# A change to a kernel

A Trainium2 kernel in Tile. Each change is traced through the code before it is run; then its result is given, and at the end why.

## The inputs

From the reference program:

~~~python
D_MODEL = 1024
BATCH = 1
SEQ = 2048
DEPTH = 1
EPS = 1e-6
N_HEADS_ATT = 8
N_KV_HEADS = 2
HEAD_DIM_ATT = 64
GROUP_SIZE = N_HEADS_ATT // N_KV_HEADS
WINDOW = 128
BLOCK = 128
N_HEADS_M = 4
HEAD_DIM_M = 128
CHUNK = 128
CONV_WIDTH = 3
ATT_Q = N_HEADS_ATT * HEAD_DIM_ATT
ATT_KV = N_KV_HEADS * HEAD_DIM_ATT
M_W = N_HEADS_M * HEAD_DIM_M
MIX_WIDTH = ATT_Q + M_W
N_GATES = 4 * N_HEADS_M
IN_SIZES = [ATT_Q, ATT_KV, ATT_KV, M_W, M_W, M_W, M_W, N_GATES]
IN_COLS = int(sum(IN_SIZES))
IN_SPLITS = [int(s) for s in np.cumsum(IN_SIZES)[:-1]]
D_FF = ((8 * D_MODEL // 3 + 255) // 256) * 256
N_MOD = 6
kernel_name = "hymba_style_attn_mlstm_encoder_layer"
_drawn_inputs = setup_inputs
def setup_inputs(seed: int = 0) -> dict:
    key = jax.random.key(seed)
    ks = jax.random.split(key, 20)
    nrm = lambda k, shape, scale: jax.random.normal(k, shape, jnp.float32) * scale
    gain = lambda k, shape: 1.0 + 0.02 * jax.random.normal(k, shape, jnp.float32)
    fb = jnp.linspace(3.0, 6.0, N_HEADS_M, dtype=jnp.float32)
    b_gates = jnp.concatenate([
        nrm(ks[8], (DEPTH, N_HEADS_M), 0.1),
        fb + nrm(ks[9], (DEPTH, N_HEADS_M), 0.1),
        nrm(ks[10], (DEPTH, N_HEADS_M), 0.1),
        fb + nrm(ks[11], (DEPTH, N_HEADS_M), 0.1),
    ], axis=-1)
    return {
        "x": nrm(ks[0], (BATCH, SEQ, D_MODEL), 1.0),
        "c": nrm(ks[1], (BATCH, D_MODEL), 1.0),
        "w_mod": nrm(ks[2], (DEPTH, D_MODEL, N_MOD * D_MODEL), D_MODEL ** -0.5),
        "b_mod": nrm(ks[3], (DEPTH, N_MOD * D_MODEL), 0.02),
        "g_norm1": gain(ks[4], (DEPTH, D_MODEL)),
        "w_in": nrm(ks[5], (DEPTH, D_MODEL, IN_COLS), D_MODEL ** -0.5),
        "conv_w": nrm(ks[6], (DEPTH, CONV_WIDTH, 2 * M_W), CONV_WIDTH ** -0.5),
        "conv_b": nrm(ks[7], (DEPTH, 2 * M_W), 0.02),
        "b_gates": b_gates,
        "sink": nrm(ks[12], (DEPTH, N_HEADS_ATT), 0.5),
        "g_attn_out": gain(ks[13], (DEPTH, ATT_Q)),
        "g_mlstm_out": gain(ks[14], (DEPTH, M_W)),
        "w_out": nrm(ks[15], (DEPTH, MIX_WIDTH, D_MODEL), MIX_WIDTH ** -0.5),
        "g_norm2": gain(ks[16], (DEPTH, D_MODEL)),
        "w_ffn_in": nrm(ks[17], (DEPTH, D_MODEL, 2 * D_FF), D_MODEL ** -0.5),
        "w_ffn_out": nrm(ks[18], (DEPTH, D_FF, D_MODEL), D_FF ** -0.5),
        "g_final": gain(ks[19], (D_MODEL,)),
    }
def setup_inputs(seed=0):
    import zlib
    import numpy as np
    out = dict(_drawn_inputs(seed))
    spreads = {}
    factors = {'g_norm1': 6.535,
     'conv_b': 200.0,
     'sink': 8.0,
     'g_attn_out': 63.798,
     'g_mlstm_out': 100.645,
     'g_norm2': 13.715,
     'g_final': 22.283}
    for name, (base, spread) in spreads.items():
        noise = np.random.default_rng([zlib.crc32(name.encode()), seed]).standard_normal(out[name].shape)
        drawn = base * np.exp(spread * noise) if base else spread * noise
        out[name] = __import__('jax').numpy.asarray(drawn.astype(out[name].dtype))
    for name, factor in factors.items():
        out[name] = (out[name] * factor).astype(out[name].dtype)
    return out
~~~

## The kernel

This version passes the check below. Parts that the changes do not touch are left out, as marked.

~~~python
import math
from collections import deque
from contextlib import ExitStack
from functools import partial
from itertools import chain, cycle
import concourse.bass as bass
import concourse.tile as tile
from concourse import mybir
from concourse.masks import make_identity
from concourse._compat import with_exitstack
F32 = mybir.dt.float32
F32R = mybir.dt.float32r
# ... lines 13 to 19 left out
P = 128
T = 2048
D = 1024
KT = D // P
# ... lines 24 to 26 left out
HA, KV, HD = 8, 2, 64
HM = 4
# ... lines 29 to 36 left out
):
# ... lines 38 to 44 left out
    pp = ctx.enter_context(tc.tile_pool(name="psum", bufs=2, space=PSUM))
# ... lines 46 to 51 left out
    vst_d = dp.tile([T, KV, 2, HD], F32, name="vst_d")
    vaug_d = dp.tile([T, HM, 129], F32, name="vaug_d")
    qk_d = dp.tile([2, HM, NB, P, 512], F32, name="qk_d")
    qst_d = dp.tile([HA, P, T], F32, name="qst_d")
    kst_d = dp.tile([KV, 2, P, T], F32, name="kst_d")
    mxa_d = dp.tile([NT, 512, P], F32, name="mxa_d")
    mxm_d = dp.tile([HM, NT, P, P], F32, name="mxm_d")
    og_d = dp.tile([NT, HM, P, P], F32, name="og_d")
    x1_d = dp.tile([T, D], F32, name="x1_d")
    bc_d = dp.tile([HM, NT, 4, P], F32, name="bc_d")
# ... lines 62 to 77 left out
    gml = cp.tile([P, HM], F32, name="gml")
    O_G1, O_BM, O_G2, O_CB, O_CW, O_GA, O_GM, N_A, N_B = 0, 8, 56, 64, 72, 96, 100, 56, 48
    def rsqrt(pl, v, n, d, tag, bufs=2):
# ... lines 81 to 102 left out
        while any(f is g for f in fill):
            pull()
    def split(src, hi, lo):
        act.activation(hi, src, AF.Copy)
        dve.tensor_tensor(lo, src, hi.bitcast(F32), SUB)
    xs, s2s = ExitStack(), ExitStack()
    hp = ctx.enter_context(tc.tile_pool(name="big", bufs=1, side="left"))
    def big(i, name, shape=(P, 2, 512), dt=F32R):
        return hp.tile(list(shape), dt, tag=f"big{i}", name=name)
    class Kt:
        def __init__(self, n, name):
            self.t = [[big(8 * n + 4 * z + i, name) for i in range(4)] for z in range(2)]
# ... lines 115 to 123 left out
    def scaled(xt, r, on_act=False):
        for i, t in enumerate(xt):
            if on_act:
                act.activation(t, t, AF.Copy, scale=r[:, i:i + 1])
            else:
                dve.tensor_scalar(t, t, r[:, i:i + 1], None, MUL)
    def turned(t, xt, k, tag, gs, shift):
# ... lines 131 to 134 left out
    def turn0(k, tag=None):
        ps = bank(tag or "bd"[k % 2], "trn")
        for i in range(4):
            pe.transpose(ps[:, i * P:(i + 1) * P], xts[0][i][:, k * P:(k + 1) * P], ident)
        return ps
    def kept0(k):
        return raw0[k // 2 - 1][:, k % 2]
    def operand0(k, ps, between=None):
        t = s1.tile([P, 512], F32, tag="ntmp", name="ntmp", bufs=2)
        for o in (hT[0](0, k), t):
            act.activation(o, kept0(k) if ps is None else ps, AF.Identity, bias=mod[:, 0, k:k + 1], scale=gs1[:, k:k + 1])
            if between:
                between()
                between = None
        return t
    def operand_low(k, t):
        dve.tensor_tensor(hT[0](1, k), t, hT[0](0, k).bitcast(F32), SUB)
    def turned_split(pl, xt, k, gs, shift, dst):
        t = pl.tile([P, 512], F32, tag="ntmp", name="ntmp", bufs=2)
        turned(t, xt, k, "bd"[k % 2], gs, shift)
# ... lines 155 to 157 left out
    def load_mod(m, z):
        r = []
        for k in range(0, KT, 2):
            w = big(wm_slots[0], "wmod", (P, 2, 512), F32)
# ... lines 162 to 200 left out
    def cols_steps(c0, cut=False):
# ... lines 202 to 209 left out
        act.activation(hi, r, AF.Copy)
# ... lines 211 to 244 left out
            f()
        if dues:
            if i % 3 == 2 and dues[0][0] <= 0:
                sp.dma_start(*dues.popleft()[1:])
            for r in dues:
                r[0] -= 1
    maskb = cp.tile([P, 2, P], F32, name="maskb")
    s1 = xs.enter_context(tc.tile_pool(name="sx", bufs=2, side="left", reuse_waits="tile"))
    with tc.tile_pool(name="sw", bufs=2, side="right", reuse_waits="tile") as sw:
        hand, pre = ExitStack(), ExitStack()
        others = {getattr(mybir.EngineType, e) for e in ("DVE", "Activation", "Pool", "SP")}
        hand.enter_context(tc.manual_schedule(engines={mybir.EngineType.PE}))
        pre.enter_context(tc.manual_schedule(engines=others))
        c8 = s1.tile([8, P], F32, name="c8", bufs=1)
        rows = [s1.tile([n, P], F32, name="rows", bufs=1) for n in (N_A, N_B)]
        sp.dma_start(c8, c.rearrange("o (a b) -> (o a) b", b=P))
        for src, o, n in ((g_norm1, O_G1, 8), (b_mod, O_BM, 48)):
            act.dma_start(rows[0][o:o + n, :], src.rearrange("o (a b) -> (o a) b", b=P))
        def load_x(n):
            r = [None] * 4
            for i in (0, 3, 1, 2) if n == 2 else range(4):
                t = (big(20 + 4 * n + i, "xt", (P, D), F32) if n in (1, 2) else
                     s1.tile([P, D], F32, tag="x4", name="xt", bufs=4))
                sp.dma_start(t, x[(4 * n + i) * P:(4 * n + i + 1) * P, :])
                r[i] = t
            return r
        xts = [load_x(0)]
        wm = {(m, 0): load_mod(m, 0) for m in (1, 0)}
        ps = bank("a", "colps")
        pe.transpose(ps[:, :KT], c8, ident[:KT, :KT])
        cc8 = s1.tile([P, KT], F32, name="cc8", bufs=1)
        th = s1.tile([P, KT], F32, name="th", bufs=1)
        dve.tensor_copy(cc8, ps[:, :KT])
        act.activation(th, cc8, AF.Tanh, scale=0.5)
        dve.scalar_tensor_tensor(sc_col, th, 1.0, cc8, ADD, MUL)
        dve.tensor_scalar(sc_col, sc_col, 0.5, None, MUL)
        sc_row = big(23, "sc_row", (P, KT, P), F32)
        dve.tensor_copy(sc_row, sc_col.unsqueeze(2).to_broadcast([P, KT, P]))
        def columns_of(z, o, n):
            ps = bank("ac"[z], "colps")
            pe.transpose(ps[:, :n], rows[z], ident[:n, :n])
            dve.tensor_copy(cols[:, o:o + n], ps[:, :n])
        columns_of(0, 0, N_A)
        dve.memset(maskb, 0.0)
        pool.affine_select(maskb[:, 0, :], maskb[:, 0, :], pattern=[[1, P]], compare_op=ALU.is_ge,
                           fill=NEG, base=0, channel_multiplier=-1)
        pool.affine_select(maskb[:, 1, :], maskb[:, 1, :], pattern=[[-1, P]], compare_op=ALU.is_ge,
                           fill=NEG, base=0, channel_multiplier=1)
        bg = sw.tile([P, 16], F32, name="bg", bufs=1)
        NA, NV = 272, 384
        wh = sw.tile([P, KT, NA + NV], F32R, name="wnh", bufs=1)
        wl = sw.tile([P, KT, NA + NV], F32R, name="wnl", bufs=1)
        BD = (slice(0, 4), slice(4, 8))
        def scales(z):
            dve.scalar_tensor_tensor(gs1[:, BD[z]], mod[:, 1, BD[z]], 1.0, cols[:, O_G1 + 4 * z:O_G1 + 4 * z + 4], ADD, MUL)
        def load_nat(z):
            w4 = w_in[z * 512:(z + 1) * 512].rearrange("(k p) c -> p k c", p=P)
            r = [big(16 + 4 * z, "wnr", (P, 4, 144), F32)] + [big(17 + 4 * z + i, "wnr", (P, 2, 512), F32) for i in range(2)]
            sp.dma_start(r[0][:, :, 0:128], w4[:, :, C_VA:C_VA + 128])
            sp.dma_start(r[0][:, :, 128:144], w4[:, :, C_G:C_G + 16])
            for i in range(2):
                sp.dma_start(r[1 + i], w4[:, 2 * i:2 * i + 2, C_VM:C_VM + 512])
            return r
        def nat_part(z, i):
# ... lines 309 to 317 stand in the diff
        def square1(ssq, xt, i):
            jk = s1.tile([P, D], BF16, tag="junk", name="junk", bufs=1)
            act.activation(jk, xt[i], AF.Square, accum_out=ssq[:, i:i + 1])
        def norm1(n, xt, ssq=None):
            hT.append(Kt(n, f"hT{n}"))
            r = rsqrt(s1, squares(s1, xt) if ssq is None else ssq, 4, D, "rs")
            yield True
            for i in range(4):
                scaled([xt[i]], r[:, i:i + 1], n == 1 and i == 3)
            yield True
            for k in range(KT):
                turned_split(s1, xt, k, gs1, mod[:, 0, :], hT[n])
                yield True
        wrow = deque(["big16", "big17", "big18", "big20"])
        rows_todo = deque((m, z) for m in (2, 3, 4, 5) for z in range(2))
        rows_open = deque()
        class ModRow:
            def __init__(self):
                self.m, self.z = rows_todo.popleft()
                self.w, self.hl = [], None
            def load(self):
                for k in range(0, KT, 2):
                    w = (hp if "b" in wrow[0] else sw if "m" in wrow[0] else wp).tile([P, 2, 512], F32, tag=wrow[0], name="wmod", bufs=1)
                    wrow.rotate(-1)
                    sp.dma_start(w, w_mod[k * P:(k + 2) * P, self.m * D + self.z * 512:self.m * D + (self.z + 1) * 512]
                                 .rearrange("(k p) c -> p k c", p=P))
                    self.w.append(w)
            def sums(self):
                self.acc = sw.tile([P, 512], F32, tag="macch" if self.m in (3, 4) and self.z else "macc", name="macc", bufs=1)
                if not self.w:
                    self.load()
                for k in range(KT):
                    w = self.w[k // 2][:, k % 2, :]
                    if k == 0:
                        dve.tensor_scalar(self.acc, w, sc_col[:, 0:1], None, MUL)
                    else:
                        dve.scalar_tensor_tensor(self.acc, w, sc_col[:, k:k + 1], self.acc, MUL, ADD)
            def halves(self):
                self.row = (s1 if self.m == 2 else wp).tile([1, 512], F32, tag="mrow" if self.m == 2 else "oth", name="brow", bufs=1)
                sp.dma_start(self.row, b_mod[:, self.m * D + self.z * 512:self.m * D + (self.z + 1) * 512])
                self.hl = [sw.tile([P, 512], F32R, tag=f"macc{i}", name=f"macc{i}", bufs=1) for i in "hl"]
                split(self.acc, *self.hl)
            def out(self):
                m, z = self.m, self.z
                if self.hl:
                    ps = bank("c", "modrow")
                    for i in range(2):
                        pe.matmul(ps, ones_r, self.hl[i], start=i == 0, stop=i == 1)
                    dve.tensor_tensor(self.row, ps[:1, :], self.row, ADD)
                    sp.dma_start(gate_d[m // 5:m // 5 + 1, z * 512:(z + 1) * 512], self.row)
                else:
                    ps = bank("c", "modps")
                    column_sums(ps, self.acc, ones, True, True)
                    mod_bias(m, z, ps)
        def vec(steps):
            for f in steps:
                if f == "L":
                    rows_open.append(ModRow())
                    rows_open[-1].load()
                elif f == "S":
                    if not rows_open or hasattr(rows_open[-1], "acc"):
                        rows_open.append(ModRow())
                    rows_open[-1].sums()
                elif f == "h":
                    rows_open[0].halves()
                else:
                    rows_open.popleft().out()
        def nat_mm(n, i, pa, pv, ks, by_k=False):
            parts = [(o, cs, k) for o, cs in ((pa[:, :NA], slice(0, NA)), (pv[:, :NV], slice(NA, NA + NV))) for k in ks]
            for o, cs, k in sorted(parts, key=lambda t: t[2]) if by_k else parts:
                lh, ll = (hT[n](s, k, slice(i * P, (i + 1) * P)) for s in (0, 1))
                mm3(o, lh, ll, wh[:, k, cs], wl[:, k, cs], k == 0, k == KT - 1)
                yield True
        wn = [load_nat(0)]
        wm[1, 1] = load_mod(1, 1)
        wm[0, 1] = load_mod(0, 1)
        wn.append(load_nat(1))
        xts.append(load_x(1))
        sp.dma_start(bg, b_gates[0].partition_broadcast(P))
        raw0 = [big(28 + i, "raw0", (P, 2, 512), F32) for i in range(3)]
        for src, o, n in ((g_norm2, O_G2, 8), (conv_b, O_CB, 8), (conv_w[0], O_CW, 24), (g_attn_out, O_GA, 4), (g_mlstm_out, O_GM, 4)):
            sp.dma_start(rows[1][o - N_A:o - N_A + n, :], src.rearrange("o (a b) -> (o a) b", b=P))
        hT.append(Kt(0, "hT0"))
        ssq = squares(s1, xts[0])
        r = rsqrt(s1, ssq, 4, D, "rs")
        s10, s00 = ModSum(1, 0, "c"), ModSum(0, 0, "c")
        def warm(n, tag):
            ps = bank(tag, "warm")
            for _ in range(n):
                pe.matmul(ps[:, :P], ones, ones, start=True, stop=True)
        warm(18, "g")
        s10.pe(0, 1, 3, 5)
        s10.dve(2, 4, 6)
        s10.pe(7)
        scaled(xts[0], r, True)
        s10.total()
        s00.dve(0)
        s10.bias()
        s00.pe(1, 3)
        t0, t1 = turn0(0), turn0(1)
# ... lines 418 to 441 stand in the diff
                pe.matmul(o, hT[0](1, k, ts), wh[:, k, cs], start=False, stop=False)
        s11, s01 = ModSum(1, 1, "d"), ModSum(0, 1, "b")
        raw = []
        def keep():
# ... lines 446 to 459 stand in the diff
        s11.bias()
        s01.pe(6, 7)
        ssq1 = s1.tile([P, 4], F32, tag="ssq", name="ssq")
        for i in range(-1, 2):
            nat_hi(1, i)
        for i in range(-1, 1):
            nat_lo(1, i)
        s01.total()
        products_low(3, parts)
        s01.bias()
        scales(1)
        for k in range(4, KT):
            t = operand0(k, None, partial(nat_hi, 1, k - 4) if k > 5 else None)
            if k < 6:
                i = k - 4
                jk = s1.tile([P, D], BF16, tag="junk", name="junk", bufs=1)
                dve.tensor_tensor_reduce(out=jk, in0=xts[1][i], in1=xts[1][i], op0=MUL, op1=ADD, scale=1.0, scalar=0.0,
                                         accum_out=ssq1[:, i:i + 1])
            if k > 4:
                nat_lo(1, k - 4)
            operand_low(k, t)
            if k < 6:
                products0(k)
        xts.append(load_x(2))
        for i in (2, 3):
            square1(ssq1, xts[1], i)
        gn = cp.tile([P, 2, 2, HM, NT], F32, name="gn")
        bgv = bg.rearrange("p (d y h) -> p y d h", d=2, y=2)
        ssqs = {1: ssq1, 2: s1.tile([P, 4], F32, tag="ssq2", name="ssq", bufs=1)}
# ... lines 489 to 495 stand in the diff
                next(nrm)
                if n:
                    next(nrm)
            if n == 1:
                wrow = deque(["big24", "big25", "big26", "big27"])
                columns_of(1, N_A, N_B)
                dve.tensor_scalar(cvw, cols[:, O_CW:O_CW + 24].rearrange("p (j k) -> p j k", j=3), 0.5, None, MUL)
                dve.tensor_scalar(cvb, cols[:, O_CB:O_CB + KT], 0.5, None, MUL)
                dve.tensor_scalar(gml, cols[:, O_GM:O_GM + HM], 0.5, None, MUL)
            if n + 1 == NB:
                w_first = proj_cols(C_KM)
            for i in range(4):
                tt = 4 * n + i
                if tt < 3:
                    pa, pv = ops[i]
                else:
                    pa, pv = bank("g", "pa"), bank("a", "pv")
                ev = EVERY[n][i]
                if tt == 4:
                    vec("L")
                    xts.append(load_x(3))
                if tt == 5:
                    pre.close()
                for j, _ in enumerate(nat_mm(n, i, pa, pv, range(6 if tt < 3 else 0, KT), tt in (0, 4))):
                    if (tt, j) in SQ2:
                        square1(ssqs[2], xts[2], SQ2.index((tt, j)))
                    if (tt, j) == (4, 9):
                        nrm = norm1(2, xts[2], ssqs[2])
                        next(nrm)
                        next(nrm)
                    if ev and j % ev == ev - 1 or tt == 3 and j in (4, 6, 8, 10, 12, 13, 14, 15):
                        next(nrm, None)
                    if j == KT:
                        vec(VECS.get(tt - 0.5, ""))
                if tt == 10:
                    deque(nrm, 0)
                    wrow = deque(["w1h", "w1l", "wm0", "wm1"])
# ... lines 533 to 540 stand in the diff
                dve.tensor_tensor(vs[:, :, 1, :], pav, vs[:, :, 0, :].bitcast(F32), SUB)
                dve.tensor_tensor(gn[:, :, :, :, tt], pa[:, 128:144].rearrange("p (d y h) -> p y d h", d=2, y=2), bgv, ADD)
                act.activation(va[:, 1:, :128], pv[:, :384].rearrange("p (h d) -> p h d", d=128), AF.Copy)
                if tt == 0:
                    next(nrm)
                pool.memset(va[:, :, 128:129], 1.0)
                vec(VECS.get(tt, ""))
                sp.dma_start(vst_d[tt * P:(tt + 1) * P], vs.bitcast(F32))
                sp.dma_start(vaug_d[tt * P:(tt + 1) * P], va)
        assert not rows_open and not rows_todo
        dve.scalar_tensor_tensor(gs2, mod[:, 4, :], 1.0, cols[:, O_G2:O_G2 + KT], ADD, MUL)
    s2 = s2s.enter_context(tc.tile_pool(name="s2", bufs=2, side="right", reuse_waits="tile"))
    rT, wT, eT, dec = (s2.tile([P, P], F32, name=n, bufs=1) for n in ("rT", "wT", "eT", "dec"))
    def proj_mm(ps, w, n):
        for k in range(KT):
            for i in range(3):
                pe.matmul(ps, w[i == 2][:, k, :], hT[n](i == 1, k), start=(k == 0 and i == 0),
                          stop=(k == KT - 1 and i == 2))
                yield True
    def conv_tile(j, h, ws_=None):
        w = cols_take() if ws_ is None else ws_[0]
        kk = j * HM + h
        w0, w1, w2 = (cvw[:, i, kk:kk + 1] for i in range(3))
        edge = s2.tile([P, 2 * NB], F32, tag="edge", name="edge")
        prev = None
        def finish(a, n):
            t = s2.tile([P, 512], F32, tag="ctanh", name="ctanh")
            act.activation(t, a, AF.Tanh)
            def rest():
                dve.scalar_tensor_tensor(a, t, 1.0, a, ADD, MUL)
                dues.append([6, qk_d[j, h, n], a])
            posts.append([4, rest])
        for n in range(NB):
            ps = bank("g", "gps")
            for i, _ in enumerate(proj_mm(ps, w, n)):
                at_step(n, i, h > 0)
                yield True
            a = s2.tile([P, 512], F32, tag="cacc", name="cacc", bufs=4)
            act.activation(a, ps, AF.Identity, bias=cvb[:, kk:kk + 1], scale=w1)
            act.activation(edge[:, 2 * n:2 * n + 2], ps[:, 0:512:511], AF.Copy)
            if prev is not None:
                act.activation(prev[:, 511:512], edge[:, 2 * n:2 * n + 1], AF.Identity, bias=prev[:, 511:512], scale=w2)
                act.activation(a[:, 0:1], edge[:, 2 * n - 1:2 * n], AF.Identity, bias=a[:, 0:1], scale=w0)
            dve.scalar_tensor_tensor(a[:, 1:], ps[:, :511], w0, a[:, 1:], MUL, ADD)
            dve.scalar_tensor_tensor(a[:, :511], ps[:, 1:], w2, a[:, :511], MUL, ADD)
            if prev is not None:
                posts.append([5, partial(finish, prev, n - 1)])
            prev = a
        posts.append([5, partial(finish, prev, NB - 1)])
    def qk_att(pl, tags, j):
        w = cols_take()
        for n in range(NB):
            ps = bank("g", "gps")
            for i, _ in enumerate(proj_mm(ps, w, n)):
                at_step(n, i)
                yield True
            ts = slice(n * 512, (n + 1) * 512)
            hi = pl.tile([P, 512], F32R, tag=tags[0][0], name="qhi", bufs=tags[0][1])
            lo = pl.tile([P, 512], F32R, tag=tags[1][0], name="qlo", bufs=tags[1][1])
            s = 0.125 if j < 4 else 1.0
            act.activation(hi, ps, AF.Copy, scale=s)
            posts.append([2, partial(dve.scalar_tensor_tensor, lo, ps, s, hi.bitcast(F32), MUL, SUB)])
            for i in range(2):
                rs = slice(i * 64, (i + 1) * 64)
# ... lines 605 to 638 left out
    def load_v(h, n):
        va = s2.tile([P, 4, 129], F32, tag="mv", name="mv", bufs=3)
        sp.dma_start(va, vaug_d[n * 512:(n + 1) * 512, h, :].rearrange("(c p) d -> p c d", p=P))
        return va
# ... lines 643 to 648 left out
    def mlstm(h, nb, nf, last):
# ... lines 650 to 658 left out
        def keys(k_c, cc):
            if cc not in kns:
# ... lines 661 to 663 left out
                act.activation(kns[cc], tp[:, :P], AF.Copy)
            return kns[cc]
        def weighted(d, cc):
# ... lines 667 to 671 left out
            else:
                act.activation(vw, blk[n][-1][:, i, :], AF.Copy, scale=wT[:, rr:rr + 1])
# ... lines 674 to 709 left out
        ends = {NT - 1: 0} if h < HM - 1 else {4 * n + 3: n for n in range(NB)}
# ... lines 711 to 724 left out
        def scores(cc):
# ... lines 726 to 728 left out
            qt, kt, va = blk[n]
            q_c, k_c, va_c = qt[:, i * P:(i + 1) * P], kt[:, i * P:(i + 1) * P], va[:, i, :]
            s = bank("db"[cc % 2], "sps")
# ... lines 732 to 772 left out
        def square(cc):
# ... lines 774 to 776 left out
            if cc in ends:
                later.append([1, partial(norm, ends[cc], n)])
        def norm(n0, n):
            r = rsqrt(s2, ssq[:, 4 * n0:4 * n + 4], 4 * (n + 1 - n0), P, f"mr{n - n0}")
            lag = 2 * (n > n0)
            for j in range(n0, n + 1):
                later.append([j - n0 + lag, partial(scale, j, r[:, 4 * (j - n0):4 * (j - n0) + 4])])
                later.append([3 * (j - n0) + 3 + lag, partial(store, j, out_[j])])
        def scale(j, r):
            pool.tensor_tensor(out_[j], out_[j], r.unsqueeze(2).to_broadcast([P, 4, P]), MUL)
        def store(n, hst):
            tp = bank("b" if h < HM - 1 else "a", "htp")
            for i in range(4):
                pe.transpose(tp[:, i * P:(i + 1) * P], hst[:, i, :], ident)
            act.activation(hst.rearrange("p c t -> p (c t)"), tp, AF.Copy, scale=gml[:, h:h + 1])
# ... lines 792 to 825 left out
    class Unit:
# ... lines 827 to 852 left out
            if i >= self.nk:
                return
            tp = bank("bcc"[i], "atp")
            for g in range(4):
                pe.transpose(tp[:, g * P:(g + 1) * P], self.p[g][:, i * P:(i + 1) * P], ident)
            hi = s3.tile([P, 512], F32R, tag="apth", name="apth", bufs=3)
            lo = s3.tile([P, 512], F32R, tag="aptl", name="aptl", bufs=3)
            split(tp, hi, lo)
            self.pt.append((hi, lo))
        def values(self, i):
            if i >= self.nk:
                return
            if i == 0:
                self.o = bank("d", "ao")
            hi, lo = self.pt[i]
            pe.matmul(self.o, self.v[:, i, :], hi, start=(i == 0), stop=False)
            pe.matmul(self.o, self.v[:, i, :], lo, start=False, stop=(i == self.nk - 1))
            if i == self.nk - 1:
                t = s3.tile([64, 512], F32, tag="at", name="at")
                act.activation(t, self.o[64:128, :], AF.Copy)
                dve.tensor_tensor(t, self.o[0:64, :], t, ADD)
                sp.dma_start(mxa_d[self.bi, self.kv * 256:(self.kv + 1) * 256].rearrange("(g d) t -> d g t", g=4),
                             t.rearrange("d (g t) -> d g t", g=4))
    gbig = s2.tile([P, NT, 129], F32, tag="cb", name="gates", bufs=1)
    free = iter(range(NT))
    def gt(name, w=1):
        t = gbig[:, next(free), :P]
        return t if w == 1 else t[:, :w]
    def gates():
        ps = bank("c", "gps")
        gnf = gn.rearrange("p y d h c -> p y (d h c)")
        for y in range(2):
            pe.transpose(ps[:, y * P:(y + 1) * P], gnf[:, y, :], ident)
        yield 2
        ig, fg = gt("ig"), gt("fg")
        act.activation(fg, ps[:, P:2 * P], AF.Copy)
        act.activation(ig, ps[:, :P], AF.Copy)
        e, u, l, t2 = gt("ge"), gt("gu"), gt("gl"), gt("gt2")
        dve.scalar_tensor_tensor(e, fg, -1.0, fg, MUL, MIN)
        act.activation(e, e, AF.Exp)
        dve.tensor_scalar(u, e, 1.0, None, ADD)
        act.activation(l, u, AF.Ln)
        dve.scalar_tensor_tensor(t2, u, -1.0, e, ADD, SUB)
        dve.reciprocal(u, u)
        dve.tensor_tensor(t2, t2, u, MUL)
        b, r, cm, zr = gt("gb"), gt("grr"), gt("gcm"), gt("gz")
        dve.memset(zr, 0.0)
        rw = s2.tile([1, 3, P], F32, tag="mv", name="rw", bufs=3)
        dve.memset(rw, 0.0)
        dve.tensor_tensor(l, t2, l, SUB)
        dve.scalar_tensor_tensor(l, fg, 0.0, l, MIN, ADD)
        lo_, hi_ = slice(0, 64), slice(64, 128)
        dve.tensor_tensor_scan(b[lo_], ones[lo_], l[lo_], 0.0, MUL, ADD)
        dve.tensor_tensor_scan(b[hi_, ::-1], ones[hi_, ::-1], l[hi_, ::-1], 0.0, MUL, ADD)
        dve.tensor_tensor(r, ig, b, SUB)
        dve.tensor_tensor_scan(cm[lo_], zr[lo_], r[lo_], -3e38, ADD, MAX)
        dve.tensor_tensor_scan(cm[hi_, ::-1], zr[hi_, ::-1], r[hi_, ::-1], -3e38, ADD, MAX)
        st = gt("gst", 2)
        for sl, j in ((lo_, 127), (hi_, 0)):
            dve.tensor_copy(st[sl, 0:1], b[sl, j:j + 1])
            dve.tensor_tensor(st[sl, 1:2], b[sl, j:j + 1], cm[sl, j:j + 1], ADD)
        yield 42
        ps = bank("c", "rps")
        for j in range(2):
# ... lines 917 to 922 stand in the diff
                q = slice(d * 64 + h * NT, d * 64 + (h + 1) * NT)
                o_, b_, a_ = mn[:, q], sr[:, 0, q], sr[:, 1, q]
                if d:
                    o_, b_, a_ = o_[:, ::-1], b_[:, ::-1], a_[:, ::-1]
                dve.tensor_tensor_scan(o_, b_, a_, 0.0, ADD, MAX)
        mpv = rw[:, 0, :].rearrange("o (q c) -> o q c", c=NT)
        mnv = mn.rearrange("o (q c) -> o q c", c=NT)
        dve.tensor_copy(mpv[:, 0:4, 1:], mnv[:, 0:4, :-1])
# ... lines 931 to 938 stand in the diff
        pe.matmul(ps[:, P:2 * P], ones[:1, :], rw[:, 2, :], start=True, stop=True)
        mc = gt("gmc", 2)
        dve.tensor_copy(mc, ps[:, :2])
        act.activation(dec, ps[:, P:2 * P], AF.Copy)
        ux, it, em, wr = gt("gux"), gt("git"), gt("gem"), gt("gwr")
        dve.tensor_scalar(ux, cm, mc[:, 0:1], None, MAX)
        act.activation(it, ux, AF.Exp, bias=mc[:, 0:1], scale=-1.0)
        act.activation(wr, r, AF.Exp, bias=mc[:, 1:2])
        dve.tensor_tensor(em, b, ux, ADD)
# ... lines 948 to 954 stand in the diff
        ps = bank("c", "gps2")
        for j, s in enumerate((r, wr, em)):
            pe.transpose(ps[:, j * P:(j + 1) * P], s, ident)
        for j, o in enumerate((rT, wT, eT)):
            dve.tensor_copy(o, ps[:, j * P:(j + 1) * P])
        yield 1 << 30
    def w_out_load(c_, k):
        r = [s2.tile([P, 2, 256], F32, tag="mqk", name=t, bufs=4) for t in ("bx", "by")]
        for t, k_ in zip(r, (k, k + 4)):
            sp.dma_start(t, w_out[k_ * P:(k_ + 1) * P].rearrange("p (m c) -> p m c", m=2)[:, :, c_ * 256:(c_ + 1) * 256])
        return r
    def w_out_gate(c_):
        gb = (wp.tile([P, 2, 256], F32, tag="oth", name="gb", bufs=1) if c_ else
              s2.tile([P, 2, 256], F32, tag="mv", name="gb", bufs=3))
        for m in range(2):
            sp.dma_start(gb[:, m, :], gate_d[0, m * 512 + c_ * 256:m * 512 + (c_ + 1) * 256].partition_broadcast(P))
        return gb
    def w_out_ops():
        at_ = [(c_, k) for c_ in range(2) for k in range(4)]
        ready, gb = deque([w_out_load(*at_[0])]), [w_out_gate(0)]
        ready.append(w_out_load(*at_[1]))
        gb.append(w_out_gate(1))
        out_ = ()
        for n, (c_, k) in enumerate(at_):
            at = 16 + 26 * n + 10 * (n > 3)
            cs = slice(c_ * 256, (c_ + 1) * 256)
            yield at + 3
            bx, by = ready.popleft()
            pool.tensor_tensor(bx, bx, gb[c_], MUL)
            yield at + 6
            pool.tensor_tensor(by, by, gb[c_], MUL)
            yield at + 8
            for o in out_:
                sp.dma_start(*o)
            yield at + 11
            if 0 < n < len(at_) - 1:
                ready.append(w_out_load(*at_[n + 1]))
            ta = s2.tile([P, 2, 256], F32, tag="bc", name="ts", bufs=3)
            tb = s2.tile([P, 2, 256], F32, tag="hst", name="ts", bufs=4)
            for t, f, g in ((ta[:, 1], bx[:, 1], bx[:, 0]), (tb[:, 0], by[:, 1], bx[:, 1]),
                            (ta[:, 0], by[:, 1], ta[:, 1]), (tb[:, 1], by[:, 0], ta[:, 0])):
                pool.tensor_tensor(t, f, g, SUB)
            yield at + 19
            for u, t in ((0, bx[:, 0]), (1, by[:, 0]), (5, by[:, 1])):
                sp.dma_start(wo_d[u, k][:, cs], t)
            out_ = [(wo_d[2:4, k, :, cs].rearrange("u p c -> p u c"), ta), (wo_d[4, k][:, cs], tb[:, 0]), (wo_d[6, k][:, cs], tb[:, 1])]
        yield at + 34
        for o in out_:
            sp.dma_start(*o)
        yield 1 << 30
    w_second = proj_cols(C_QM)
    win = ExitStack()
    steps = [gates(), w_out_ops()]
    due = [0, next(steps[1])]
    win.enter_context(tc.manual_schedule(engines={getattr(mybir.EngineType, e) for e in ("DVE", "Activation", "Pool", "SP")}))
    third = []
    cols_next.extend([C_QM + P] + [c + h * P for h in (2, 3) for c in (C_KM, C_QM)] + [C_QA + j * P for j in (4, 0, 1, 2, 3)]
                     + [C_OM + h * P for h in range(HM)])
    convs = [[conv_tile(j, h, ([w_first], [w_second])[1 - j] if h == 0 else third if (j, h) == (1, 1) else None) for j in (1, 0)]
             for h in range(HM)]
    for h in range(HM):
        fill.extend(convs[h])
    for i in range(2 * 96 + 60):
        for j, g in enumerate(steps):
# ... lines 1019 to 1032 left out
    for h in range(HM):
# ... lines 1034 to 1038 left out
        mlstm(h, 3, 9 if h < HM - 1 else 8, last)
# ... lines 1040 to 1070 left out
    TO = [4 * n + i for n in BO for i in range(4)]
# ... lines 1072 to 1076 left out
    def start_wo(u):
        hl = [[big(4 * u + 2 * z + i, "wo") for i in range(2)] for z in range(2)]
# ... lines 1079 to 1081 left out
    def wo_hi(u, j):
        hi, lo = (t[j] for t in wo[u])
        act.activation(hi, lo.bitcast(F32), AF.Copy)
# ... lines 1085 to 1091 left out
    class Pair:
        def __init__(self, p):
            self.tt = TO[2 * p]
            self.pl = mx if p else w0
            self.ops = {}
        def load_a(self):
            self.a = (big(31, "ma", (P, 2, 4, P), F32) if self.tt in (TO[6], TO[12]) else
                      self.pl.tile([P, 2, 4, P], F32, tag="ma", name="ma"))
            sp.dma_start(self.a.rearrange("p i k t -> p (i k) t"),
                         mxa_d.rearrange("n (k p) t -> (n k) p t", p=P)[4 * self.tt:4 * self.tt + 8].rearrange("a p t -> p a t"))
        def load_m(self):
            self.m = self.pl.tile([P, 2, 4, P], F32, tag="mm", name="mm")
            for i in range(2):
                sp.dma_start(self.m[:, i], mxm_d[:, self.tt + i].rearrange("h p t -> p h t"))
        def load_gate(self):
            self.og = wp.tile([P, 2, 4, P], F32, tag="wraw", name="og", bufs=1)
            sp.dma_start(self.og.rearrange("p i k t -> p (i k) t"), og_d[self.tt:self.tt + 2].rearrange("i h p t -> p (i h) t"))
# ... lines 1109 to 1143 left out
        def hi(self, u):
            self.ops[u] = mring_tile(("mA11", "mA12", "mS2", "mS1", "mS3", "mS4", "mA22")[u])
            act.activation(self.ops[u][:, 0, :], self.part(u), AF.Copy)
# ... lines 1147 to 1175 left out
    order = [(bi, kv) for kv in range(KV) for bi in range(NT)]
# ... lines 1177 to 1221 left out
    def load_xr(tt):
        xr = mx.tile([P, D], F32, tag="xr", name="xr", bufs=5)
        sp.dma_start(xr, x[tt * P:(tt + 1) * P, :])
# ... lines 1225 to 1232 left out
    def out_proj(pr, xr, after):
        M0, M1 = slice(0, 512), slice(512, 1024)
        b1, b2, b5 = bank("g", "ops"), bank("c", "ops"), bank("a", "ops")
        for u, (ps, first, i, m) in enumerate(((b1, True, 0, M0), (b2, True, 0, M0), (b1, False, 0, M1), (b5, True, 1, M1),
                                               (b1, False, 1, M1), (b5, False, 0, M1), (b1, False, 1, M0))):
            w, (hi, lo) = pr.ops[u], wo[u]
            for k in range(4):
# ... lines 1240 to 1242 left out
                if k == 3:
                    dve.tensor_tensor(xr[i][:, m], xr[i][:, m], ps, ADD)
                    if u > 4:
                        i = u - 5
                        sp.dma_start(x1_d[(pr.tt + i) * P:(pr.tt + i + 1) * P, :], xr[i])
# ... lines 1248 to 1256 left out
    xr = [load_xr(nxt.tt)]
# ... lines 1258 to 1276 left out
    xr.append(load_xr(nxt.tt + 1))
# ... lines 1278 to 1289 left out
    class Rows:
# ... lines 1291 to 1297 left out
        def scale(self, r):
            for i in range(2):
                act.activation(self.xr[i], self.xr[i], AF.Copy, scale=r[:, i:i + 1])
# ... lines 1301 to 1306 left out
        def turn(self, k):
            t = self.new()
            ps = bank("bd"[self.n % 2], "trn")
# ... lines 1310 to 1316 left out
        def step(self, i):
# ... lines 1318 to 1335 left out
            if i in (20, 25):
                g = 2 * (i > 20)
                b11, b12, b22 = self.t[g], self.b12, self.b22
                t1 = wp.tile([P, 512], F32, tag="oth", name="n1", bufs=1) if g else self.new()
                dve.tensor_tensor(t1, b12, b11, SUB)
                dve.tensor_tensor(b11, b22, t1, SUB)
                pool.tensor_tensor(b12, b22, b12, SUB)
                t4 = self.t[g + 1]
                self.done = [("B22", g, b22), ("T1", g, t1), ("T2", g, b11), ("T3", g, b12)]
# ... lines 1345 to 1353 left out
    def norm2(hh, z, tags, lead):
# ... lines 1355 to 1370 left out
        for i in range(4):
            act.activation(xt[i], xt[i], AF.Copy, scale=r[:, i:i + 1])
            yield True
        if z == 0:
            for k in range(KT):
                t = new()
                turned(t, xt, k, tags[k % 2], gs2, mod[:, 3, :])
                yield True
                sp.dma_start(op["B11" if k < 4 else "B21"][k % 4], t)
        else:
            for k in range(4):
# ... lines 1382 to 1384 left out
                turned(b12, xt, k, tags[0], gs2, mod[:, 3, :])
                yield True
                turned(b22, xt, k + 4, tags[1], gs2, mod[:, 3, :])
# ... lines 1388 to 1397 left out
    def refill_ops(hh, ahead=None):
# ... lines 1399 to 1403 left out
        def start(u):
            hls.append([[big(4 * u + 2 * z + i, OPS[u]) for i in range(2)] for z in range(2)])
            if u not in ahead:
                fetch(u, [t.bitcast(F32) for t in hls[u][1]])
        def finish(u, part=slice(None)):
            raw_ = ahead.get(u) or [t.bitcast(F32) for t in hls[u][1]]
            for f, hi, lo in list(zip(raw_, *hls[u]))[part]:
                act.activation(hi, f, AF.Copy)
# ... lines 1412 to 1415 left out
    ring = deque([("big", f"big{i}") for i in range(28, 32)] + [("w", f"w{i}{z}") for i in (1, 0) for z in "hl"]
                 + [("xp", f"r{i}") for i in range(4)])
    pools = {"w": wp, "big": hp}
# ... lines 1419 to 1433 left out
    def weights(raw, early=False, last_first=False):
        g, a21, a22 = raw
        a11, a12 = g[:, :512], g[:, 512:]
        ws_ = {}
        def part(n, f):
            t = ws_[n] = ring_tile(n)
            act.activation(t[:, 0, :], f, AF.Copy)
# ... lines 1441 to 1463 left out
        yield [ws_[n] for n in ("A11", "A12", "S2", "S1", "S3", "S4", "A22")]
# ... lines 1465 to 1478 left out
    for p in range(NPR):
# ... lines 1480 to 1482 left out
        after = lambda u: None
# ... lines 1484 to 1493 left out
        for i in range(28):
            if i == 0 and p:
                xr0.append(load_xr(cur.tt + 1))
            if i == 9 and nxt:
                xr = [load_xr(nxt.tt)]
# ... lines 1499 to 1511 left out
            elif nxt:
                if i == 2:
                    root = nxt.columns()
                if i == 3:
                    parts = [(root, 2, 512)] + ([(prev.ssq, 2, D)] if prev else [])
                    r = rsqrt(mx, parts, 2 * len(parts), None, f"ar{len(parts)}")
# ... lines 1518 to 1533 left out
            if nx2:
# ... lines 1535 to 1538 left out
                if i == st["sq"][0]:
                    sq = big(30, "msq", (P, 2, 4, P), F32)
# ... lines 1541 to 1563 left out
    with tc.tile_pool(name="ff", bufs=1, side="right", reuse_waits="tile") as ff:
# ... lines 1565 to 1574 left out
        def pair(hh, j, ws_, hop, after=lambda u: None, then=lambda u: None, low_last=False, eng=pool):
# ... lines 1576 to 1588 left out
            s1_, g0, t0, u2, c5, u3 = (ot(n) for n in ("s1", "g0", "t0", "u2", "c5", "u3"))
            ps1, ps2, ps5 = bank("g", "fp"), bank("c", "fp"), bank("a", "fp")
            prod(0, ps1, True)
            act.activation(s1_, ps1, AF.Copy)
# ... lines 1593 to 1597 left out
            act.activation(u2, ps1, AF.Copy)
            act.activation(t0, g0, AF.Tanh, scale=0.5)
            dve.scalar_tensor_tensor(g0, t0, 1.0, g0, ADD, MUL)
            then(2)
            prod(3, ps5, True)
            act.activation(c5, ps5, AF.Copy)
            then(3)
            prod(4, ps1)
            act.activation(u3, ps1, AF.Copy)
# ... lines 1607 to 1610 left out
            act.activation(t0, u2, AF.Tanh, scale=0.5)
            dve.scalar_tensor_tensor(u2, t0, 1.0, u2, ADD, MUL)
# ... lines 1613 to 1641 left out
        norms = deque([norm2(1, 0, "bd", 4), norm2(1, 1, "bd", 1)])
# ... lines 1643 to 1648 left out
        raw, = raws
        ahead1 = None
        for n, (hh, j) in enumerate(units[:-1]):
# ... lines 1652 to 1655 left out
            else:
                more_w = weights(raw, False, n == 0)
            STEPS = (0, 0, 0, 2, 2, 1, 2) if n == 0 else (0, 0, 1, 1, 2, 2, 1)
            def beside(u):
                nonlocal nxt_w, raw, ahead1
# ... lines 1661 to 1669 left out
                if u == 6 and wseq:
                    raw = load_raw(wseq.popleft())
# ... lines 1672 to 1681 left out
        wring = deque([("big", f"big{i}") for i in (29, 30, 31, 28)])
# ... lines 1683 to 1690 left out
        def split_a(ah, al):
            act.activation(ah, al.bitcast(F32), AF.Copy)
# ... lines 1693 to 1696 left out
        def split_w(f):
            w = from_ring(wring, "w2", (P, 2, 512))
            act.activation(w[:, 0, :], f, AF.Copy)
# ... lines 1700 to 1703 left out
        def load_w2(b, k):
            if b < 2:
                if k < 2:
                    t = xp.tile([P, 512], F32, tag="n2", name="w2n", bufs=5)
                else:
                    if b == 0:
                        W2[2][k, "x"] = big(k, "w2x", dt=F32)
# ... lines 1711 to 1713 left out
            else:
                if k % 2 == 0:
                    W2[2][k // 2, "y"] = big(KH + k // 2, "w2y", dt=F32)
# ... lines 1717 to 1779 left out
        def x1_row(tt, slot):
            t = big(slot, "x1r", (P, D), F32)
            sp.dma_start(t, x1_d[tt * P:(tt + 1) * P, :])
# ... lines 1783 to 1797 left out
        def row1(i):
            tt = TO[8 * (i // 4) + 4 + i % 4]
            xr = x1_row(tt, i % 2)
# ... lines 1801 to 1808 left out
            sp.dma_start(out[tt * P:(tt + 1) * P, :], z)
# ... lines 1810 to 1817 left out
        def evac(u, i, ps):
            if u == "A11":
                ra.append(big(16 + i, "ra", (P, D), F32))
            if u == "S3":
                rb.append(big(24 + i, "rb", (P, D), F32) if i < 4 else
# ... lines 1823 to 1833 left out
            else:
                row0_half(i, 0, ps)
                tt = TO[8 * (i // 4) + i % 4]
                r = root(sq0[i][:, 0:1], sq0[i][:, 1:2])
                act.activation(a[:, M[1]], a[:, M[1]], AF.Copy, scale=r[:, 0:1])
                dve.scalar_tensor_tensor(a[:, M[0]], a[:, M[0]], r[:, 0:1], gfb[0], MUL, MUL)
                sp.dma_start(out[tt * P:(tt + 1) * P, :], a)
        eight = "gacbdcag"
        FIRST = ("A11", "S1", "A12")
        for u in ("A11", "S2", "S3", "A22", "S1", "S4", "A12"):
# ... lines 1844 to 1846 left out
            if u == "A12":
                wring.extend([("big", f"big{i}") for i in range(11, 16)])
# ... lines 1849 to 1860 left out
            if u == "A12":
                aring.extendleft(("ff", "xt") if i is None else ("big", f"big{i}")
# ... lines 1863 to 1892 left out
~~~

## The check

Each version is built for the chip and then run in the instruction-level simulator with its race detector on. The run must end, and the outputs must be finite and agree with the reference within bounds. A version can fail by a data race, a semaphore race, a deadlock, NaN or inf, wrong values, a read of memory that it has not written, or a refusal by the build. The simulator fills memory that was never written with NaN and refuses most reads of bytes that still belong to an earlier tile. Tile gives a tile its slot at its first write; tiles of one tag take their slots in the order in which the code first writes them, while other ready work may be reordered; a deadlock over slots is found when the kernel is built.

## Change 1, to the kernel above

~~~diff
--- before.py
+++ after.py
@@ -309,9 +309,11 @@
             if i < 0:
                 return BD[z], slice(0, 144), wn[z][0]
             return 4 * z + i, slice(144, NA + NV), wn[z][1 + i // 2][:, i % 2]
+        def nat_hi_args(z, i):
+            k, hc, v = nat_part(z, i)
+            return wh[:, k, hc], v
         def nat_hi(z, i):
-            k, hc, v = nat_part(z, i)
-            act.activation(wh[:, k, hc], v, AF.Copy)
+            act.activation(*nat_hi_args(z, i), AF.Copy)
         def nat_lo(z, i):
             k, hc, v = nat_part(z, i)
             dve.tensor_tensor(wl[:, k, hc], v, wh[:, k, hc].bitcast(F32), SUB)
@@ -418,24 +420,22 @@
         s00.dve(2, 4, 5, 6)
         s00.pe(7)
         s00.total()
-        t2 = turn0(2, "g")
-        warm(4, "c")
-        nat_hi(0, -1)
-        nat_lo(0, -1)
+        warm(5, "g")
         s00.bias()
         scales(0)
-        dve.tensor_copy(kept0(2), t2)
         ops = {i: (bank("gga"[i], "pa"), bank("acc"[i], "pv")) for i in range(3)}
         def products0(k, turned=(), low=True):
             parts = [(ops[i][m][:, :w], slice(i * P, (i + 1) * P), slice(o, o + w))
                      for i in range(3) for m, w, o in ((0, NA, 0), (1, NV, NA))]
+            if not k:
+                parts = parts[1::2] + parts[::2]
             for z, w in enumerate((wh, wl)):
                 for o, ts, cs in parts:
                     pe.matmul(o, hT[0](0, k, ts), w[:, k, cs], start=k == 0 and not z, stop=False)
-            r = [(t, turn0(t, "db"[t % 2])) for t in turned[:1]]
+            r = [(t, turn0(t, "bd"[t % 2])) for t in turned[:1]]
             if low:
                 products_low(k, parts)
-            r += [(t, turn0(t, "db"[t % 2])) for t in turned[1:]]
+            r += [(t, turn0(t, "bd"[t % 2])) for t in turned[1:]]
             return r, parts
         def products_low(k, parts):
             for o, ts, cs in parts:
@@ -446,14 +446,17 @@
             for k, ps in raw:
                 act.activation(kept0(k), ps, AF.Copy)
         for k in range(4):
-            t = operand0(k, (t0, t1, None, None)[k], partial(nat_hi, 0, k))
+            t = operand0(k, (t0, t1, None, None)[k], partial(nat_hi, 0, k if k else -1))
+            if not k:
+                dve.tensor_copy(*nat_hi_args(0, 0))
             nat_lo(0, k)
+            if not k:
+                nat_lo(0, -1)
             operand_low(k, t)
             keep()
-            raw, parts = products0(k, ((3, 4), (5,), (6,), (7,))[k], k < 3)
+            raw, parts = products0(k, ((2, 3), (4, 5), (6, 7), ())[k], k < 3)
             if k:
                 s11.dve(*((0, 1, 2), (3,), (4, 5, 6))[k - 1])
-        keep()
         s11.pe(7)
         s11.total()
         s01.dve(*range(6))
@@ -489,7 +492,7 @@
         VECS = {4.5: "S", 5.5: "h", 6: "SO", 7: "h", 7.5: "SO", 8.5: "SO", 10.5: "SO", 11.5: "S", 12: "O", 12.5: "SO", 13.5: "hS", 14: "O",
                 14.5: "h", 15: "O"}
         SQ2 = ((4, 0), (4, 2), (4, 4), (4, 6))
-        EVERY = ((0, 0, 0, 0), (0, 5, 5, 5), (0, 0, 2, 0), (0, 0, 0, 0))
+        EVERY = ((0, 0, 0, 0), (0, 0, 3, 4), (0, 0, 2, 0), (0, 0, 0, 0))
         for n in range(NB):
             if n in (0, 2):
                 nrm = norm1(n + 1, xts[n + 1], ssqs.get(n + 1))
@@ -533,8 +536,11 @@
                     xs.close()
                     wp = ctx.enter_context(tc.tile_pool(name="w", bufs=1, side="left", reuse_waits="tile"))
                     wslots.extend([(wp, 0), (wp, 1)])
-                vs = sw.tile([P, KV, 2, HD], F32R, tag="vs", name="vs")
-                va = sw.tile([P, HM, 129], F32, tag="va", name="va")
+                if tt == 2:
+                    vs, va = big(19, "vs", (P, KV, 2, HD)), big(23, "va", (P, HM, 129), F32)
+                else:
+                    vs = sw.tile([P, KV, 2, HD], F32R, tag="vs", name="vs")
+                    va = sw.tile([P, HM, 129], F32, tag="va", name="va")
                 pav = pa[:, :128].rearrange("p (k d) -> p k d", k=KV)
                 act.activation(vs[:, :, 0, :], pav, AF.Copy)
                 act.activation(va[:, 0, :128], pa[:, 144:272], AF.Copy)
@@ -917,6 +923,7 @@
             pe.matmul(ps[:1, j * P:(j + 1) * P], st[:, j:j + 1], ident, start=True, stop=True)
         sr = s2.tile([1, 3, P], F32, tag="mv", name="sr", bufs=3)
         act.activation(sr[:, 0:2].rearrange("o j r -> o (j r)"), ps[:1, :2 * P], AF.Copy)
+        yield 49
         mn = sr[:, 2]
         for d in range(2):
             for h in range(HM):
@@ -931,8 +938,9 @@
         dve.tensor_copy(mpv[:, 4:8, :-1], mnv[:, 4:8, 1:])
         dve.tensor_tensor(rw[:, 1, :], sr[:, 0, :], mn, SUB)
         dve.tensor_tensor(rw[:, 2, :], rw[:, 1, :], rw[:, 0, :], ADD)
+        yield 82
         act.activation(rw[:, 2, :], rw[:, 2, :], AF.Exp)
-        yield 72
+        yield 92
         ps = bank("c", "cps")
         for j in range(2):
             pe.matmul(ps[:, j:j + 1], rw[:, j, :], ones[:1, 0:1], start=True, stop=True)
@@ -948,7 +956,7 @@
         act.activation(em, em, AF.Exp, scale=-1.0)
         dve.tensor_scalar(it, it, float(128 ** -0.5), None, MUL)
         dve.tensor_scalar(ux, ux, -1.0, None, MUL)
-        yield 96
+        yield 116
         for d, sl in ((0, lo_), (1, hi_)):
             sp.dma_start(bc_d[:, :, d, :].rearrange("h c t -> (h c) t"), ux[sl])
             sp.dma_start(bc_d[:, :, 2 + d, :].rearrange("h c t -> (h c) t"), it[sl])
~~~

### Trace

1. Hunks in order.
 - `nat_hi` is refactored through a new `nat_hi_args(z, i)` returning `(wh[:, k, hc], v)`.
 - `t2 = turn0(2, "g")`, `warm(4, "c")`, the early `nat_hi(0, -1)`/`nat_lo(0, -1)` and the DVE copy into `kept0(2)` go; `warm(5, "g")` comes in. `products0` reorders its parts at k = 0, and turn tags become `"bd"[t % 2]`.
 - The k loop does `nat_hi(0, -1)` inside `operand0(0)`, a DVE copy for part 0, and new turn lists; the trailing `keep()` goes.
 - `EVERY[1]` becomes (0, 0, 3, 4).
 - At tt = 2, `vs` and `va` live in big19 and big23.
 - `gates()` gains yields 49 and 82; 72 becomes 92 and 96 becomes 116.

2. Refactor. `act.activation(*nat_hi_args(z, i), AF.Copy)` passes out, in, func in the old positions. `nat_hi(1, i)` and the partials with k > 5 still reach the same slices.

3. Is every `wh`/`wl` slice of half 0 written before it is read?
 - i = -1 covers k 0..3, columns 0:144. ACT writes it as `between` of `operand0(0)`, and `nat_lo(0, -1)` follows on DVE.
 - i = 0 covers k = 0, columns 144:656, written by `dve.tensor_copy(*nat_hi_args(0, 0))` before `nat_lo(0, 0)` reads it.
 - i = 1..3 come from `partial(nat_hi, 0, k if k else -1)` at k = 1..3.
 - All four `nat_lo` calls precede `products0` of their own k. No slice is missing, and none is read early.

4. Is the new DVE copy legal, and does it give the value the split needs? Both operands are SBUF with 512 elements per partition: F32 in, F32R out. DVE already writes F32R in `nat_lo` (`wl`) and in `operand_low`. The low part is computed from the stored `wh` bits, `v - wh.bitcast(F32)`, so the pair follows whatever rounding the copy makes. The Trainium skill does not say how an F32R write rounds. This leaves a small numerical doubt, confined to k = 0, with no printed line showing a loss.

5. Are the kept transposes all there?
 - k = 0: `raw` is empty at `keep()`; `products0(0, (2, 3))` then turns 2 into b and 3 into d.
 - k = 1: `keep()` writes `kept0(2)` and `kept0(3)`; 4 goes to b, 5 to d.
 - k = 2: `operand0(2, None)` reads `kept0(2)`, written one trip earlier. `keep()` stores 4 and 5; 6 goes to b, 7 to d.
 - k = 3: `operand0(3)` reads `kept0(3)`; `keep()` stores 6 and 7; the turn list is `()`, so `raw` ends empty.
 - The removed last `keep()` therefore had nothing left to do, and k = 4..7 read only written chunks.

6. Can PE, in code order, wait on something that waits for PE? Treat b and d as one slot each, the strictest case.
 - `turn0(2)` on b waits for both `operand0(0)` activations of t0; these need the mod columns, `gs1` and, between them, the `nat_hi(0, -1)` load.
 - `turn0(3)` on d, after the low products of k = 0, waits for the two reads of t1 in `operand0(1)`. ACT reaches them with no need of later PE work: the second `ntmp` slot is free, and `nat_hi(0, 1)` needs only a DMA.
 - `turn0(4)` waits for the keep of 2, which follows `operand0(1)` on ACT.
 - At k = 2, `ntmp` reuses its first slot after `operand_low(0)` on DVE, ahead of `s11.dve`.
 - `s11` uses d after chunk 7 and `s01` uses b after chunk 6, both read by the keep of k = 3, which stands before `s11.pe(7)`. The waits run forward only. The body of `ModSum` is left out, but its calls keep their order.

7. Part order and PSUM at k = 0. `parts[1::2] + parts[::2]` is pv0, pv1, pv2, pa0, pa1, pa2. By tag: a gets pv0 then pa2, c gets pv1 then pv2, g gets pa0 then pa1. Each output is its own bank tile, and `start=k == 0 and not z` is the first matmul on every one of them. The skill's PSUM page makes a first-flag matmul clear the whole 2 KiB bank, which is harmless where no other group shares it. The c tiles follow the `s10` and `s00` sums, whose `bias()` calls stand before. The `warm` tiles are unread and precede pa0 on PE.

8. `EVERY[1]`. A row of `nat_mm` yields 2 × 8 = 16 steps. The old row gave 3 × 3 = 9 advances. The new one gives j = 2, 5, 8, 11, 14 at tt 6 and j = 3, 7, 11, 15 at tt 7, also 9. `norm1(2)` had its two opening advances at (4, 9) and needs 8 for k = 0..7. hT[2] is complete before tt 8 reads it, with one advance spare through `next(nrm, None)`.

9. big19 and big23 at tt = 2.
 - `vs` is 256 × 4 = 1024 bytes and `va` is 516 × 4 = 2064, both inside the 4096-byte slot. Types match: F32R by default for `vs`, with `vs.bitcast(F32)` on the store, and F32 for `va`.
 - The earlier tenant of big23 is `sc_row`. The printed mod sums that could use it finish before the row loop; `ModRow` uses `sc_col`. The user of `sc_row` is in left-out lines.
 - The next tenant is hT[2] (`Kt(2)`, tags 16..23), called at (4, 9) and first written at tt 6. It waits for the two stores of tt 2, which depend on nothing later.
 - `wrow` in its first two settings takes 16, 17, 18, 20 and 24..27; `load_x(2)` takes 28..31. No printed tenant intervenes.

10. `gates()`. `sr` is copied out of the c bank before yield 49; the scans, `mpv` writes, the subtraction and the addition run before 82, the Exp after it, and the matmuls on `rw[:, 2, :]` after 92. Nothing is read across a yield before its writer. The three `mv` slots hold `rw`, `sr` and `gb`, as before. The dues rise 2, 42, 49, 82, 92, 116 within 252 trips, so `bc_d` is stored before `mlstm`. The stepping body is left out.

11. Weighing. No fault followed from the printed lines. The riskiest new access is `turn0(3)` on bank d while t1 may still be unread; the slot wait on the `operand0(1)` reads closes it without a cycle. The remaining doubts are the F32R rounding of the DVE copy and the unseen users of big19 and big23. The forecast is that the version should pass.

Verdict before the run: it passes the check (chance of passing: 84 in 100).

### Result

The version passed the check.

## Why change 1 passed

A near version deadlocked:

~~~text
DeadlockException: Deadlock detected!
Tile va_679 (needed by I-685, InstMemset from kernel.py::552) is waiting for a slot of tag 'big31' of pool 'big' (bufs=1); all of that tag's slots are held by xt_582.
Tile trn_736 (needed by I-737, InstMatmult from kernel.py::133) is waiting for a slot of tag 'b' of pool 'psum' (bufs=1); all of that tag's slots are held by trn_706.
Tile brow_1226 (needed by I-1227, InstDMACopy from kernel.py::359) is waiting for a slot of tag 'mrow' of pool 'sx' (bufs=1); all of that tag's slots are held by brow_1064.
[cut]
~~~

From that version to this one:

~~~diff
--- before.py
+++ after.py
@@ -538,5 +538,5 @@
                     wslots.extend([(wp, 0), (wp, 1)])
                 if tt == 2:
-                    vs, va = big(19, "vs", (P, KV, 2, HD)), big(31, "va", (P, HM, 129), F32)
+                    vs, va = big(19, "vs", (P, KV, 2, HD)), big(23, "va", (P, HM, 129), F32)
                 else:
                     vs = sw.tile([P, KV, 2, HD], F32R, tag="vs", name="vs")
~~~

The place most easily broken is the slot borrowed at tt == 2: `big(23, "va", (P, HM, 129), F32)`. A `big` tag has one slot, so the previous tenant must end without needing work that waits for the new tile or stands held behind its first write. The printed earlier tenant of big23 is `sc_row`; its later printed neighbour is `hT[2]` (`Kt(2)` covers tags 16 to 23), whose tile in big23 is first written at tt 7 and waits for that slot only on the store of `va` at tt 2.

The near version differs only in `big(31, "va", ...)`. `load_x(2)` takes `big(20 + 4 * n + i, "xt", ...)`, tags 28 to 31, and stands before the row loop. Its tile for i = 3 is big31, the only printed tile named `xt` in that tag, so it is the xt_582 of the message. That tile is still read by `square1(ssqs[2], xts[2], ...)` at tt 4, then scaled by `norm1(2, ...)` at (4, 9) and turned in tt 6 and 7. Those reads come after the tt 2 writes of `va` in code order, and `manual_schedule` likely holds that order on PE, ACT and DVE. So `va` waits for reads behind itself, as the message says: va_679, needed by the memset, waits for big31, held by xt_582. The deciding rule comes from the code and the message.

On a chip. No chip run of this version is shown, and a pass in the simulator leaves that open.

The trace in hindsight. The forecast was right. Step 9 decided it: it lists the tenants of big19 and big23, puts `load_x(2)` on 28..31 and sees that `hT[2]` waits only for the tt 2 stores. Recounted: `va` is 4 × 129 × 4 = 2064 bytes in a 4096-byte slot; `EVERY[1]` gives 5 + 4 = 9 advances, 8 needed.

Step 11 ranked `turn0(3)` on bank d first; the near run points at the borrowed slot instead. The message names one holder of tag b, which fits step 6's one-slot assumption for b.

The pass settles, in the simulator, the `F32R` doubt of step 4 and the unseen users in step 9. Steps 6, 9 and 10 rested partly on left-out bodies.

To carry over. When a change places a tile in a one-slot tag of another buffer, list that tag's tenants in code order and check that the previous tenant's last read is coded before the new tile's first write or, if it is coded after, does not wait for that write or for work held behind it.
